# A change to a kernel

A Trainium2 kernel in Tile. Each change is traced through the code before it is run; then its result is given, and at the end why.

## The inputs

From the reference program:

~~~python
D_MODEL = 1024
BATCH = 1
SEQ = 256
DEPTH = 1
POOL_WIDTH = D_MODEL // 2
POOL_WINDOWS = (2, 4, 8, 16)
N_POOL_GROUPS = len(POOL_WINDOWS)
POOL_GROUP = POOL_WIDTH // N_POOL_GROUPS
N_HEADS = 8
HEAD_DIM = 64
ATTN_WIDTH = N_HEADS * HEAD_DIM
MOBA_BLOCK = 256
MOBA_TOPK = 3
Q_CHUNK = 32
D_FF = 4 * D_MODEL
N_BRANCHES = 2
IN_WIDTH = POOL_WIDTH + 3 * ATTN_WIDTH + N_BRANCHES * D_MODEL
EPS = 1e-6
NEG = -1e30
DEPTH_2 = 2
MIX_WIDTH = D_MODEL
CONV_WIDTH = MIX_WIDTH // 2
ATT_WIDTH = MIX_WIDTH - CONV_WIDTH
N_ATT_HEADS = ATT_WIDTH // HEAD_DIM
N_CONV_GROUPS = CONV_WIDTH // HEAD_DIM
CONV_K = 3
N_MEM = 256
N_XHEADS = 4
XHEAD_DIM = D_MODEL // N_XHEADS
D_FF_2 = 2816
Q_BLOCK = 128
IN_COLS = 3 * CONV_WIDTH + 3 * ATT_WIDTH + N_ATT_HEADS
SPLITS = [CONV_WIDTH, 2 * CONV_WIDTH, 3 * CONV_WIDTH,
          3 * CONV_WIDTH + ATT_WIDTH, 3 * CONV_WIDTH + 2 * ATT_WIDTH,
          3 * CONV_WIDTH + 3 * ATT_WIDTH]
_drawn_inputs = setup_inputs
def setup_inputs(seed=0):
    out = dict(first_inputs(seed))
    for name, value in second_inputs(seed + 1).items():
        if name != "x":
            out[name + "_2"] = value
    return out
def setup_inputs(seed=0):
    import zlib
    import numpy as np
    out = dict(_drawn_inputs(seed))
    spreads = {}
    factors = {'b_gate': 8.0,
     'pool_scale': 2.986,
     'norm_mix_post': 2.843,
     'norm_mlp_pre': 3.272,
     'norm_mlp_post': 3.352,
     'g_xattn_2': 7.108,
     'g_mem_2': 4.807}
    for name, (base, spread) in spreads.items():
        noise = np.random.default_rng([zlib.crc32(name.encode()), seed]).standard_normal(out[name].shape)
        drawn = base * np.exp(spread * noise) if base else spread * noise
        out[name] = __import__('jax').numpy.asarray(drawn.astype(out[name].dtype))
    for name, factor in factors.items():
        out[name] = (out[name] * factor).astype(out[name].dtype)
    return out
~~~

## The kernel

This version passes the check below. Parts that the changes do not touch are left out, as marked.

~~~python
from collections import deque
from contextlib import ExitStack
import numpy as np
import concourse.bass as bass
import concourse.tile as tile
from concourse import mybir
from concourse._compat import with_exitstack
F32 = mybir.dt.float32
F32R = mybir.dt.float32r
I32 = mybir.dt.int32
AF = mybir.ActivationFunctionType
ALU = mybir.AluOpType
AX = mybir.AxisListType
P = 128
S = 256
D = 1024
NT = 2
# ... lines 18 to 26 left out
class Chain:
    def __init__(self, steps, ready, deps):
        self.steps, self.ready, self.deps = deque(steps), ready, list(deps)
    @property
    def over(self):
        return not self.steps
class Side:
    def __init__(self):
        self.chains = []
        self.tick = 0
    def push(self, *steps, deps=()):
        steps = [f if isinstance(f, tuple) else (1, f) for f in steps]
        ch = Chain([f for _, f in steps], self.tick + steps[0][0], deps)
        ch.delays = deque([d for d, _ in steps[1:]])
        self.chains.append(ch)
        return ch
    def push3(self, fn, age=3):
        return self.push((age, fn))
# ... lines 45 to 52 left out
        for ch in self.chains:
# ... lines 54 to 57 left out
    def force(self, ch):
        for d in ch.deps:
            self.force(d)
        while not ch.over:
            self.step(ch)
    def want(self, d, key):
        while key not in d:
            ch = next(c for c in self.chains if key in getattr(c, "gives", {}).get(id(d), ()))
            self.force(ch)
        return d[key]
    def gives(self, ch, d, keys):
        ch.gives = {id(d): set(keys)}
        return ch
# ... lines 71 to 76 stand in the diff
        self.units = []
        for key in order:
            name, g, c0, n = key
            for r in range(0, n, RAW_CH):
                m = min(RAW_CH, n - r)
                for j in range(0, m, UNIT_CH):
                    if key == order[0] and r + j == 0:
# ... lines 84 to 86 left out
        self.raw = {}
# ... lines 88 to 95 left out
        t = self.pool.tile([P, RAW_CH, 512], F32, name="raw", tag="raw", bufs=RAW_BUFS)
        for a, b in {0: ((0, 1), (1, 2), (2, 4)), 1: ((0, 2), (2, 4))}.get(self.n_raw, ((0, m),)):
            self.nc.sync.dma_start(t[:, a:b], self.dram[name][g, :, c + a:c + b])
        self.raw[name, g, c] = t
        self.n_raw += 1
    def prep(self):
        if self.done == len(self.units):
            return
        key, c, m, j, n = self.units[self.done]
        raw = self.raw[key[0], key[1], c]
        hi = self.pool.tile([P, UNIT_CH, 512], F32R, name="whi", tag="whi", bufs=W_BUFS)
# ... lines 107 to 149 left out
def tile_two_blocks(ctx: ExitStack, tc: tile.TileContext, A: dict, out: bass.AP):
    nc = tc.nc
    PSUM = bass.MemoryType.PSUM
    const = ctx.enter_context(tc.tile_pool(name="const", bufs=1))
    xp = ctx.enter_context(tc.tile_pool(name="xp", bufs=1))
    lp = ctx.enter_context(tc.tile_pool(name="lp", bufs=4))
    wp = ctx.enter_context(tc.tile_pool(name="wp", bufs=1))
    sm = ctx.enter_context(tc.tile_pool(name="sm", bufs=4))
    tk = ctx.enter_context(tc.tile_pool(name="tk", bufs=3))
    ps = ctx.enter_context(tc.tile_pool(name="ps", bufs=1, space=PSUM))
    V, ACT, PE, SY = nc.vector, nc.scalar, nc.tensor, nc.sync
    side = Side()
    W = Stream(nc, wp, order_of_weights(), A)
    def mm_tile():
        return ps.tile([P, 512], F32, name="mm", tag="mm", bufs=4)
    def tp_tile():
# ... lines 166 to 171 stand in the diff
        return tk.tile([P, 512], F32, name="junk", tag="junk", bufs=1)
    def col(name, n=1):
        return sm.tile([P, n], F32, name=name, tag=f"s{n}", bufs=24)
    def load_const(key, shape, dtype=F32, pool=const, bcast=False):
        t = pool.tile(shape, dtype, name=f"c_{key}")
        src = A[key]
# ... lines 178 to 189 left out
    def gain(n):
        return gains[:, G[n]]
    def split(hi, lo, src):
        ACT.activation(hi, src, AF.Copy)
        V.tensor_tensor(lo, src, hi.bitcast(F32), op=ALU.subtract)
    def operand(lhs, q, pool=None, name=None, n=4):
        if ("X", q) not in lhs:
            if pool is None:
                lhs["X", q] = lp.tile([P, 2, n, S], F32R, name="lx", tag="lx")
            else:
                lhs["X", q] = pool.tile([P, 2, n, S], F32R, name=name)
        return lhs["X", q]
    def tokens(X, t):
        ts = slice(t * P, (t + 1) * P)
        return X[:, 0, :, ts], X[:, 1, :, ts]
    def give(lhs, X, c0, n, j0=0, ts=range(NT)):
        for t in ts:
            hi, lo = tokens(X, t)
            for j in range(n):
                lhs[t, c0 + j] = (hi[:, j0 + j], lo[:, j0 + j])
        for j in range(n):
            lhs["m", c0 + j] = X[:, :, j0 + j]
    def split_scaled(hi, lo, src, g):
        for c in range(src.shape[1]):
            gc = g[:, c:c + 1]
            ACT.activation(hi[:, c], src[:, c], AF.Identity, scale=gc)
            V.scalar_tensor_tensor(lo[:, c], src[:, c], gc, hi[:, c].bitcast(F32), op0=ALU.mult, op1=ALU.subtract)
    def scaled(psum3, g_cols, n):
        tmp = tok("tmpT").rearrange("p (c q) -> p c q", q=P)[:, :n]
        V.tensor_tensor(tmp, psum3, g_cols.unsqueeze(2).to_broadcast([P, n, P]), op=ALU.mult)
        return tmp
    def transposes(src, n):
        pt = tp_tile().rearrange("p (c q) -> p c q", q=P)
        for c in range(n):
            PE.transpose(pt[:, c], src[:, c * P:(c + 1) * P], ident)
        return pt[:, :n]
    def x_half(lhs, t, half, gname, age):
# ... lines 227 to 233 stand in the diff
            X = operand(lhs, half)
            hi, lo = tokens(X, t)
            V.tensor_tensor(lo, keep[0], hi.bitcast(F32), op=ALU.subtract)
            give(lhs, X, half * 4, 4, ts=(t,))
        ch = side.push((age, high), low)
        side.gives(ch, lhs, [(t, half * 4 + c) for c in range(4)])
    def rstd_from(parts, width, name):
        v = col("v")
        if len(parts) == 2:
            V.scalar_tensor_tensor(v, parts[0], EPS, parts[1], op0=ALU.add, op1=ALU.add)
        else:
            V.tensor_scalar(v, parts[0], 1.0 / width, EPS, op0=ALU.mult, op1=ALU.add)
        r = col(name)
        nc.gpsimd.tensor_tensor(r, v, mhalf, op=ALU.pow)
        return r
    def sumsq(src, scale=1.0 / 32):
# ... lines 250 to 255 left out
    def batch_units(psum, lhs, t, key, first, last, final):
        name, g, c0, n = key
        done, i = 0, 0
        while done < n:
            hi, lo, m = W.get(key, i)
            for j in range(m):
                c = c0 + done + j
                xh, xl = side.want(lhs, (t, c))
# ... lines 264 to 274 left out
    def linear(name, gs, nch, lhs, evac, paired=False):
# ... lines 276 to 289 left out
    def moving(lhs, c):
        for t in range(NT):
            side.want(lhs, (t, c))
        return lhs["m", c]
    def product_ws(psum, hi, lo, xm, st, en):
        PE.matmul(psum, lhsT=hi, rhs=xm, start=st, stop=False)
        PE.matmul(psum[:, :S], lhsT=lo, rhs=xm[:, 0], start=False, stop=en)
    def linear_ws(name, gs, lhs, evac, halves=False):
        for g in gs:
            key = (name, g, 0, 8)
# ... lines 300 to 314 left out
            for b in range(4):
# ... lines 316 to 321 left out
                W.prep()
                side.pump()
                evac(g, b, pt)
    def added(dst, psum):
# ... lines 326 to 344 stand in the diff
        def evac(g, t, psum):
            sl = x[t][:, g * 512:(g + 1) * 512]
            V.scalar_tensor_tensor(sl, psum, scale[t], sl, op0=ALU.mult, op1=ALU.add)
            after(g, t)
# ... lines 349 to 359 left out
    mp = m1.enter_context(tc.tile_pool(name="m1", bufs=1))
# ... lines 361 to 365 left out
    def x_in(c):
        gc = gain("mix_pre")[:, c:c + 1]
# ... lines 368 to 375 left out
        PE.matmul(pw, lhsT=warm[:, :P], rhs=warm, start=True, stop=True)
# ... lines 377 to 395 left out
    ident = load_const("ident", [P, P])
# ... lines 397 to 404 left out
    rstd_mem = {}
    def mem_stats(t):
        def fn():
            pp = []
            for half in range(2):
                m = tok("mem")
                SY.dma_start(m, A["mem"][t * P:(t + 1) * P, half * 512:(half + 1) * 512])
                pp.append(sumsq(m))
            rstd_mem[t] = const.tile([P, 1], F32, name=f"rstd_mem{t}")
# ... lines 414 to 421 stand in the diff
    wconv = load_const("wconv", [P, 2, 3, 4])
    def evac_scaled(dst, psum, r, pre=1.0):
        if pre != 1.0:
            V.tensor_scalar(dst, psum, r, pre, op0=ALU.mult, op1=ALU.mult)
        else:
            ACT.activation(dst, psum, AF.Copy if isinstance(r, float) else AF.Identity, scale=r)
    def to_featmajor(dst, t):
        def run(src):
            def fn():
                pt = transposes(src, 4)
                ACT.activation(dst[:, :, t * P:(t + 1) * P], pt, AF.Copy)
            return fn
        return run
    def heads(hpool, qT, kT, vt, scores, emit_out, deps):
        st = {}
        def scr(t, hh):
            def fn():
# ... lines 439 to 446 left out
                Sx = hpool.tile([P, 2, 2, S], F32, name="S", tag="S", bufs=2)
                scores(Sx, sc, t, hh, nk)
                nm = col("nm", 4)
                V.tensor_reduce(nm, Sx[:, :, :, :nk].rearrange("p a b k -> p (a b) k"),
                                axis=AX.X, op=ALU.max, negate=True)
# ... lines 452 to 497 left out
    def mem_lhs(l, lhs):
        def half_of(t, half):
            def fn():
                tmp = tok("memT").rearrange("p (c q) -> p c q", q=P)
                SY.dma_start(tmp, A["memT"][t, :, half * 4:half * 4 + 4])
                V.tensor_tensor(tmp, tmp, gain(f"mem_{l}")[:, half * 4:half * 4 + 4].unsqueeze(2).to_broadcast([P, 4, P]), op=ALU.mult)
                X = operand(lhs, half)
                split(*tokens(X, t), tmp)
                give(lhs, X, half * 4, 4, ts=(t,))
            return fn
# ... lines 508 to 524 stand in the diff
            for t in range(NT):
                for k in range(2):
                    Vp[g - 2, t, k] = pool.tile([P, 512], F32R, name=f"V{g}_{t}_{k}")
        def evac(g, t, psum):
            hi, lo = (Vp[g - 2, t, k] for k in range(2))
            ACT.activation(hi, psum, AF.Identity, scale=rstd_mem[t])
            V.scalar_tensor_tensor(lo, psum, rstd_mem[t], hi.bitcast(F32), op0=ALU.mult, op1=ALU.subtract)
            if t == 1 and done is not None:
                done(g - 2)
        linear(f"w_xkv_{l}", gs, 8, lhs, evac)
    with m1:
# ... lines 536 to 539 left out
        qT = mp.tile([P, 4, S], F32, name="qT", tag="qT")
        kT = mp.tile([P, 4, S], F32, name="kT", tag="kT")
        vp_ = mp.tile([P, 4, 512], F32, name="vp", tag="vp")
        vt, pt_ = ([vp_[:, 2 * k + t] for t in range(NT)] for k in range(2))
# ... lines 544 to 551 left out
        def att_out1(t, st, deps):
            def fn():
                p3 = transposes(st["o", t], 4)
                X = operand(lhs_att, 0)
                split(*tokens(X, t), p3)
                give(lhs_att, X, 0, 4, ts=(t,))
            return side.gives(side.push((2, fn), deps=deps), lhs_att, [(t, c) for c in range(4)])
        def pool_tasks():
            yT = {}
            def band_mm(gg):
                def fn():
                    pb = tp_tile().rearrange("p (g q) -> p g q", g=2)
                    for i in range(2):
                        g = 2 * gg + i
                        PE.matmul(pb[:, i], lhsT=pt_[0][:, g * P:(g + 1) * P], rhs=band[:, g, :S], start=True, stop=False)
                        PE.matmul(pb[:, i, P:], lhsT=pt_[1][:, g * P:(g + 1) * P], rhs=band[:, g, S:], start=False, stop=True)
                    y = tok("yT").rearrange("p (g q) -> p g q", g=2)
                    ACT.activation(y, pb, AF.Copy)
                    yT[gg] = y
                return fn
            def mix_mm(gg):
                def fn():
# ... lines 574 to 578 left out
                    X = operand(lhs_pool, 0)
# ... lines 580 to 586 left out
        qk = []
# ... lines 588 to 616 left out
        lhs_mem = {}
# ... lines 618 to 628 left out
        def evac_attn(g, t, psum):
# ... lines 630 to 633 left out
            def fn():
                p3 = transposes(gt, 4)
                X = operand(lhs_m, g)
                split(*tokens(X, t), p3)
                give(lhs_m, X, g * 4, 4, ts=(t,))
# ... lines 639 to 641 left out
        def post_norm(gvec, y, rstd_next, gname, pool, pre=None):
# ... lines 643 to 648 left out
            parts = {0: [], 1: []}
            pres = {}
            lhs, _, after = norm_residual(gname, rstd_next, age=[[5, 5], [5, 5]])
            def evac(g, t, psum):
# ... lines 653 to 659 left out
                if g == 1:
# ... lines 661 to 664 left out
                    for h, yh in enumerate((y[t][:, :512], ys)):
                        sl = x[t][:, h * 512:(h + 1) * 512]
                        V.scalar_tensor_tensor(sl, yh, r, sl, op0=ALU.mult, op1=ALU.add)
                        after(h, t)
            return lhs, evac
        rstd_u2 = {}
# ... lines 671 to 701 stand in the diff
            ev(g, t, psum)
            xh = [x[t][:, k * 512:(k + 1) * 512] for k in range(2)]
            if g == 0:
                nc.gpsimd.tensor_tensor(xh[0], xh[0], gf[:, :512], op=ALU.mult)
            else:
                ACT.activation(xh[0], xh[0], AF.Identity, scale=rn[t])
                ACT.dma_start(out[t * P:(t + 1) * P, :512], xh[0])
                V.scalar_tensor_tensor(xh[1], xh[1], rn[t], gf[:, 512:], op0=ALU.mult, op1=ALU.mult)
                SY.dma_start(out[t * P:(t + 1) * P, 512:], xh[1])
        return evac
    def swiglu(l, which, lhs, rstds, gname):
# ... lines 713 to 732 stand in the diff
                        add()
                        V.tensor_tensor(sg, sg, row, op=ALU.mult)
                        ACT.activation(sg, sg, AF.Silu)
                    gu["c"] = side.push(gate, deps=(row_done,))
                    return
                add = added(su, psum)
# ... lines 739 to 750 stand in the diff
            if gname is None:
# ... lines 752 to 774 stand in the diff
                a, i = k // 2, k % 2
                h = 4 * hh + 2 * i + a
                b = cB[:, hh, a, i, 0] if t == 0 else cB[:, hh, a, i, 1:3].rearrange("p b k -> p (b k)")
                V.scalar_tensor_tensor(Sx[:, a, i, :nk], sc[:, a, i, :nk], cq[t][:, h:h + 1], b,
                                       op0=ALU.add, op1=ALU.subtract)
        qk, cbs, cv = [], [], []
        lhs_y = {}
        ratt = {}
        rconv = {}
        def att_out2(t, st, deps):
            def rs():
                ratt[t] = rstd_from([sumsq(st["o", t], 1.0)], 512, "ra")
            def fn():
                p3 = transposes(st["o", t], 4)
# ... lines 789 to 814 stand in the diff
                ACT.activation(e, e, AF.Ln, bias=one)
                V.scalar_tensor_tensor(lf[t], z, 0.0, e, op0=ALU.min, op1=ALU.subtract)
        def cums():
            pc = tp_tile()
            PE.matmul(pc[:, 0:8], lhsT=tri[:, :P], rhs=lf[0], start=True, stop=True)
            PE.matmul(pc[:, 8:16], lhsT=ones, rhs=lf[0], start=True, stop=False)
            PE.matmul(pc[:, 8:16], lhsT=tri[:, :P], rhs=lf[1], start=False, stop=True)
            for t in range(NT):
                V.tensor_copy(cq[t], pc[:, t * 8:t * 8 + 8])
# ... lines 824 to 831 stand in the diff
                    pb = tp_tile().rearrange("p (i k) -> p i k", i=2)
                    for i in range(2):
                        h = 4 * hh + 2 * i + a
                        one_h = identr[:8, h:h + 1].to_broadcast([8, P])
                        PE.matmul(pb[:, i], lhsT=one_h, rhs=cl, start=True, stop=False)
                        PE.matmul(pb[:, i], lhsT=one_h, rhs=ch, start=False, stop=True)
                    m2 = mask.unsqueeze(1).to_broadcast([P, 2, P])
                    V.tensor_tensor(cB[:, hh, a, :, 0], pb[:, :, :P], m2, op=ALU.add)
                    ACT.activation(cB[:, hh, a, :, 1], pb[:, :, :P], AF.Copy)
# ... lines 841 to 913 stand in the diff
        nlhs, _, after = norm_residual(f"x_{l}", rn)
        for c in (4, 0):
            for g, t in ((0, 0), (0, 1), (1, 0), (1, 1)):
                pt = mm_tile()
                batch(pt, lhs_y, t, (f"w_mix_out_{l}", g, c, 4), True, True, t == 1)
                if c == 0:
                    side.want(rconv, t)
                r = (rconv if c == 0 else ratt)[t]
                sl = x[t][:, g * 512:(g + 1) * 512]
                V.scalar_tensor_tensor(sl, pt, r, sl, op0=ALU.mult, op1=ALU.add)
# ... lines 924 to 940 stand in the diff
            side.gives(side.push(lambda: None, deps=dep), lhs_o,
                       [(t, 4 * g + c) for t in range(NT) for c in range(4)])
        def scr(t, g):
            def fn():
                sc = sc_tile()
                ts = slice(t * P, (t + 1) * P)
                for i in range(2):
# ... lines 948 to 956 stand in the diff
                Sx = mp.tile([P, 2, S], F32, name="S", tag="S", bufs=2)
                rs = col("rs", 4)
                for i in range(2):
                    ACT.activation(Sx[:, i], sc[:, i, :S], AF.Exp, bias=nm[:, 2 + i:3 + i], scale=rq[t],
                                   accum_out=rs[:, i:i + 1])
                V.reciprocal(rs[:, :2], rs[:, :2])
# ... lines 963 to 965 left out
        def tra(t, g):
            def fn():
# ... lines 968 to 974 left out
                ts = slice(t * P, (t + 1) * P)
                split(PT[g][0][:, :, :, ts], PT[g][1][:, :, :, ts], pt)
            return fn
        def pv(g, i):
            def fn():
                po = tp_tile().rearrange("p (c q) -> p c q", q=S)
                for c in range(2):
                    cs = slice((2 * i + c) * P, (2 * i + c + 1) * P)
                    ph, pl = (PT[g][k] for k in range(2))
                    for kb in range(2):
                        PE.matmul(po[:, c], lhsT=Vp[g, kb, 1][:, cs], rhs=ph[:, i, kb], start=kb == 0, stop=False)
                        PE.matmul(po[:, c], lhsT=Vp[g, kb, 0][:, cs], rhs=ph[:, i, kb], start=False, stop=False)
                        PE.matmul(po[:, c], lhsT=Vp[g, kb, 0][:, cs], rhs=pl[:, i, kb], start=False, stop=kb == 1)
                X = operand(lhs_o, g)
                cs = slice(2 * i, 2 * i + 2)
                split(X[:, 0, cs], X[:, 1, cs], po)
# ... lines 991 to 1012 stand in the diff
        mem_values(l, (3,) if l == 0 else (2, 3), lhs_mem, Vp, mp, push_pv)
        rn = {}
        nlhs, evac_o, _ = norm_residual(f"ffn2_{l}", rn)
        pt = [[mm_tile() for t in range(NT)] for g in range(2)]
# ... lines 1017 to 1019 left out
                if c == 4:
                    evac_o(g, t, pt[g][t])
        return nlhs, rn
    lhs, rstds = lhs_f, rstd_f
    for l in range(2):
# ... lines 1025 to 1040 stand in the diff
    return np.ascontiguousarray(w.reshape(k // P, P, n // 512, 512).transpose(2, 1, 0, 3))
def _blocks_ws(w, halves, gs=None):
    k, n = w.shape
    v = w.reshape(8, P, n // 512, 512)
    o = np.empty((n // 512, P, 4096), w.dtype)
    for g in range(n // 512):
        if gs is None or g in gs:
# ... lines 1048 to 1073 left out
def _layout(inp):
# ... lines 1075 to 1096 left out
    for l in range(2):
# ... lines 1098 to 1101 left out
        gains[:, 6 + 4 * l] = _cols(inp["g_xattn_2"][l])
        gains[:, 11 + l] = _cols(inp["g_mem_2"][l])
        gains[:, 13 + l] = _cols(inp["g_ffn2_2"][l])
        for k in (1, 2):
            gu = inp[f"w_ffn{k}_gu_2"][l].reshape(D, 2, 22, P).transpose(0, 2, 1, 3).reshape(D, 11 * 512)
# ... lines 1107 to 1113 stand in the diff
        a[f"w_xkv_{l}"] = _blocks_ws(inp["w_xkv_2"][l], False, (0, 1))
        a[f"w_xq_{l}"] = _blocks_ws(inp["w_xq_2"][l], True)
    a["gains"] = gains
    return {k: np.ascontiguousarray(v) for k, v in a.items()}
def kernel(**inputs):
# ... lines 1119 to 1128 left out
~~~

## The check

Each version is built for the chip and then run in the instruction-level simulator with its race detector on. The run must end, and the outputs must be finite and agree with the reference within bounds. A version can fail by a data race, a semaphore race, a deadlock, NaN or inf, wrong values, a read of memory that it has not written, or a refusal by the build. The simulator fills memory that was never written with NaN and refuses most reads of bytes that still belong to an earlier tile. Tile gives a tile its slot at its first write; tiles of one tag take their slots in the order in which the code first writes them, while other ready work may be reordered; a deadlock over slots is found when the kernel is built. The race detector takes semaphore waits and drains, with what follows from them, as order. Queue order serves between TensorE's matmuls and transposes, except in the row-tile case below; on another engine it does not order a compute instruction's write after an earlier compute instruction's read, whatever the distance. It also counts as data races, when nothing orders them, two engines on one PSUM bank and 32-partition quadrant, reads included; two matmuls from different row tiles of one tiling mode into one bank and quadrant; and two Pool instructions in which different Q7 cores both read or both write the same 16 partitions, the cores being counted from each operand's start partition. A wait on an engine's compute instruction covers its earlier compute instructions. Most reads of SBUF or PSUM bytes last written under another tensor's name are refused, padding included.

## Change 1, to the kernel above

~~~diff
--- before.py
+++ after.py
@@ -71,6 +71,16 @@
     def drain(self):
         while self.chains:
             self.force(self.chains[0])
+class Lease:
+    def __init__(self, side, n):
+        self.side, self.n, self.held = side, n, []
+    def room(self):
+        self.held = [c for c in self.held if not c.over]
+        while len(self.held) >= self.n:
+            self.side.force(self.held.pop(0))
+    def add(self, ch):
+        self.held.append(ch)
+        return ch
 class Stream:
     def __init__(self, nc, pool, order, dram):
         self.nc, self.pool, self.dram = nc, pool, dram
@@ -166,6 +176,10 @@
         return ps.tile([P, 512], F32, name="tp", tag="tp", bufs=2)
     def sc_tile():
         return ps.tile([P, 2, 512], F32, name="sc", tag="sc", bufs=1)
+    toks = Lease(side, 2)
+    def held(name):
+        toks.room()
+        return tok(name)
     def tok(name="tok"):
         return tk.tile([P, 512], F32, name=name, tag="tok")
     def junk():
@@ -227,7 +241,9 @@
         src = x[t][:, half * 512:(half + 1) * 512]
         keep = []
         def high():
+            toks.room()
             xg = scaled(transposes(src, 4), gain(gname)[:, half * 4:half * 4 + 4], 4)
+            toks.add(ch)
             ACT.activation(tokens(operand(lhs, half), t)[0], xg, AF.Copy)
             keep.append(xg)
         def low():
@@ -326,19 +342,12 @@
         ACT.activation(dst, psum[:, S:], AF.Copy)
         return lambda: V.tensor_tensor(dst, psum[:, :S], dst, op=ALU.add)
     def broadcast(dst, rstds):
-        dh = []
-        def diagonals():
-            d = tok("diag")[:, :S]
+        def fn():
+            pb = tp_tile()[:, :S]
             for t in range(NT):
-                V.tensor_scalar(d[:, t * P:(t + 1) * P], ident, rstds[t], None, op0=ALU.mult)
-            dh.append(tk.tile([P, 2, S], F32R, name="dh", tag="tok"))
-            split(dh[0][:, 0], dh[0][:, 1], d)
-        def sums():
-            pb = tp_tile()[:, :S]
-            for k in range(2):
-                PE.matmul(pb, lhsT=onesr, rhs=dh[0][:, 1 - k], start=k == 0, stop=k == 1)
+                PE.transpose(pb[:, t * P:(t + 1) * P], rstds[t].to_broadcast([P, P]), ident)
             ACT.activation(dst, pb, AF.Copy)
-        return [diagonals, (2, sums)]
+        return fn
     AGE = [[2, 2], [2, 2]]
     def norm_residual(gname, rstds, scale=(1.0, 1.0), age=AGE):
         lhs, parts = {}, {0: [], 1: []}
@@ -414,8 +423,6 @@
             V.tensor_copy(rstd_mem[t], rstd_from(pp, D, "rm"))
         return fn
     ones = load_const("ones", [P, P])
-    onesr = const.tile([P, P], F32R, name="onesr")
-    ACT.activation(onesr, ones, AF.Copy)
     tri = load_const("tri", [P, 2 * P])
     mask = load_const("mask", [P, P])
     bf = load_const("b_f", [P, 2, 8], bcast=True)
@@ -508,17 +515,24 @@
         for t in range(NT):
             for half in range(2):
                 side.gives(side.push(half_of(t, half)), lhs, [(t, half * 4 + c) for c in range(4)])
-    def mem_keys(l, gs, lhs, KT, kts):
-        if not kts:
-            kts.append(side.push(*broadcast(KT[:, 8], rstd_mem)))
-        row = kts[0]
+    def mem_keys(l, gs, lhs, pool, K):
+        if not K:
+            row = pool.tile([P, S], F32, name="row_mem")
+            K["row"] = side.push(broadcast(row, rstd_mem))
+            K["r"] = row
+            K["kts"] = []
+        for g in gs:
+            K[g] = pool.tile([P, 2, 4, S], F32R, name=f"K{g}")
         def evac(g, b, psum):
-            kt = KT[:, 4 * g + b]
-            add = added(kt, psum)
-            def fn():
+            d = held("key")[:, :S]
+            add = added(d, psum)
+            def high():
                 add()
-                V.tensor_tensor(kt, kt, KT[:, 8], op=ALU.mult)
-            kts.append(side.push(fn, deps=(row,)))
+                V.tensor_tensor(d, d, K["r"], op=ALU.mult)
+                ACT.activation(K[g][:, 0, b], d, AF.Copy)
+            def low():
+                V.tensor_tensor(K[g][:, 1, b], d, K[g][:, 0, b].bitcast(F32), op=ALU.subtract)
+            K["kts"].append(toks.add(side.push(high, low, deps=(K["row"],))))
         linear_ws(f"w_xkv_{l}", gs, lhs, evac)
     def mem_values(l, gs, lhs, Vp, pool, done=None):
         for g in gs:
@@ -671,31 +685,29 @@
         lhs_u2, evac_out = post_norm("norm_mix_post", [gt[:, D:] for gt in gates], rstd_u2, "mlp_pre", mp)
         mem_lhs(0, lhs_mem)
         linear("w_out", range(2), 8, lhs_m, evac_out)
-    kt_ctx = tc.tile_pool(name="kt0", bufs=1)
-    KT = kt_ctx.__enter__().tile([P, 9, S], F32, name="KT")
-    kts = []
-    mem_keys(0, (0,), lhs_mem, KT, kts)
+    kt_ctx = ExitStack()
+    K = {}
+    mem_keys(0, (0,), lhs_mem, kt_ctx.enter_context(tc.tile_pool(name="kt0", bufs=1)), K)
     with tc.tile_pool(name="h1", bufs=1) as hp:
         lhs_a = {}
         def evac_up(g, b, psum):
-            a = tok("up")[:, :S]
+            X = operand(lhs_a, g, hp, f"h{g}")
+            a = held("up")[:, :S]
             add = added(a, psum)
             def high():
                 add()
                 V.scalar_tensor_tensor(a, a, 0.0, a, op0=ALU.max, op1=ALU.mult)
-                X = operand(lhs_a, g, hp, f"h{g}")
                 ACT.activation(X[:, 0, b], a, AF.Copy)
             def low():
-                X = operand(lhs_a, g)
                 V.tensor_tensor(X[:, 1, b], a, X[:, 0, b].bitcast(F32), op=ALU.subtract)
                 give(lhs_a, X, 4 * g + b, 1, b)
-            side.gives(side.push(high, low), lhs_a, [(t, 4 * g + b) for t in range(NT)])
+            side.gives(toks.add(side.push(high, low)), lhs_a, [(t, 4 * g + b) for t in range(NT)])
         linear_ws("w_up", range(8), lhs_u2, evac_up, halves=True)
         rstd_f = {}
         lhs_f, evac_dn = post_norm("norm_mlp_post", [hp.tile([P, 512], F32, name=f"y{t}") for t in range(NT)],
                                       rstd_f, "ffn1_0", hp, rstd_u2)
         linear("w_down", range(2), 32, lhs_a, evac_dn)
-    mem_keys(0, (1,), lhs_mem, KT, kts)
+    mem_keys(0, (1,), lhs_mem, kt_ctx.enter_context(tc.tile_pool(name="kt0b", bufs=1)), K)
     def final_norm(pool, ev, rn):
         gf = load_const("g_final", [P, D], pool=pool, bcast=True)
         def evac(g, t, psum):
@@ -713,20 +725,21 @@
         with tc.tile_pool(name=f"h{which}_{l}", bufs=1) as hp:
             lhs_h = {}
             gu = {}
+            pairs = Lease(side, 2)
             row = hp.tile([P, S], F32, name="row")
             half_r = {}
             def halved():
                 for t in range(NT):
                     half_r[t] = col("hr")
                     V.tensor_scalar(half_r[t], rstds[t], 0.5, None, op0=ALU.mult)
-            diagonals, sums = broadcast(row, rstds)
-            row_done = side.push((4, diagonals), sums, halved)
+            row_done = side.push((4, broadcast(row, rstds)), halved)
             def evac(g, b, psum):
                 if b % 2 == 0:
-                    gu["s"] = tok("gu")
-                s = gu["s"]
-                sg, su = s[:, :S], s[:, S:]
+                    pairs.room()
+                    gu["s"] = hp.tile([P, 2, S], F32, name="gu", tag="gu", bufs=3)
                 j = b // 2
+                X = operand(lhs_h, g, hp, f"h{g}", 2)
+                sg, su = gu["s"][:, 0], gu["s"][:, 1]
                 if b % 2 == 0:
                     add = added(sg, psum)
                     def gate():
@@ -739,12 +752,11 @@
                 def high():
                     add()
                     V.tensor_tensor(su, su, sg, op=ALU.mult)
-                    ACT.activation(operand(lhs_h, g, hp, f"h{g}", 2)[:, 0, j], su, AF.Copy)
+                    ACT.activation(X[:, 0, j], su, AF.Copy)
                 def low():
-                    X = operand(lhs_h, g)
                     V.tensor_tensor(X[:, 1, j], su, X[:, 0, j].bitcast(F32), op=ALU.subtract)
                     give(lhs_h, X, 2 * g + j, 1, j)
-                side.gives(side.push(high, low, deps=(gu["c"],)), lhs_h, [(t, 2 * g + j) for t in range(NT)])
+                side.gives(pairs.add(side.push(high, low, deps=(gu["c"],))), lhs_h, [(t, 2 * g + j) for t in range(NT)])
             linear_ws(f"w_ffn{which}_gu_{l}", range(11), lhs, evac, halves=True)
             rn = {}
             nlhs, ev, _ = norm_residual(gname, rn, half_r)
@@ -752,23 +764,21 @@
                 ev = final_norm(hp, ev, rn)
             linear(f"w_ffn{which}_down_{l}", range(2), 22, lhs_h, ev)
         return nlhs, rn
-    def mixer(l, lhs, rstds, mp, lhs_mem, KT, kts, Vp, vp):
+    def mixer(l, lhs, rstds, mp, lhs_mem, K, Vp, vp):
         qT = mp.tile([P, 4, S], F32, name="qT")
         kT = mp.tile([P, 4, S], F32, name="kT")
         vt = [mp.tile([P, 512], F32, name=f"v{t}") for t in range(NT)]
-        zc2 = mp.tile([P, NT, 512], F32, name="zc", tag="zc")
-        zc = [zc2[:, t] for t in range(NT)]
-        zbT = mp.tile([P, 4, S], F32, name="zbT")
+        zc = mp.tile([P, 4, S], F32, name="zc", tag="zc")
+        row = mp.tile([P, S], F32, name="row")
         uT = mp.tile([P, 4, S + 2], F32, name="uT")
         V.memset(uT[:, :, :2], 0.0)
         cB = mp.tile([P, 2, 2, 2, 3, P], F32, name="cB")
         cq = [mp.tile([P, 8], F32, name=f"cq{t}") for t in range(NT)]
         lf = [mp.tile([P, 8], F32, name=f"lf{t}") for t in range(NT)]
-        wf_raw = mp.tile([P, 8, 8], F32, name="wf_raw")
+        wf_raw = tok("wf_raw")[:, :64].rearrange("p (c h) -> p c h", h=8)
         SY.dma_start(wf_raw, A[f"w_f_{l}"])
-        wfh = mp.tile([P, 8, 8], F32R, name="wfh")
-        wfl = mp.tile([P, 8, 8], F32R, name="wfl")
-        split(wfh, wfl, wf_raw)
+        wf = mp.tile([P, 8, 16], F32R, name="wf")
+        split(wf[:, :, :8], wf[:, :, 8:], wf_raw)
         one = ones[:, 0:1]
         def scores2(Sx, sc, t, hh, nk):
             for k in range(4):
@@ -789,26 +799,24 @@
                 X = operand(lhs_y, 1)
                 split_scaled(*tokens(X, t), p3, gain(f"out_{l}")[:, 4:8])
                 give(lhs_y, X, 4, 4, ts=(t,))
-            ch = side.push(rs, fn, deps=deps)
+            ch = side.push(rs, fn, deps=deps + [x_free])
             return side.gives(ch, lhs_y, [(t, 4 + c) for c in range(4)])
-        f8 = mp.tile([8, S], F32, name="f8")
+        x_free = Chain((None,), 0, ())
+        f16 = mp.tile([16, 2 * S], F32, name="f16", tag="f16")
         def forget_mm():
             pf = tp_tile()
-            for t in range(NT):
-                dst = pf[:8, t * P:(t + 1) * P]
-                for c in range(8):
-                    xh, xl = side.want(lhs, (t, c))
-                    PE.matmul(dst, lhsT=wfh[:, c], rhs=xl, start=c == 0, stop=False)
-                    PE.matmul(dst, lhsT=wfh[:, c], rhs=xh, start=False, stop=False)
-                    PE.matmul(dst, lhsT=wfl[:, c], rhs=xh, start=False, stop=c == 7)
-            V.tensor_copy(f8, pf[:8, :S])
+            for c in range(8):
+                PE.matmul(pf[:16], lhsT=wf[:, c], rhs=moving(lhs, c), start=c == 0, stop=c == 7)
+            V.tensor_copy(f16, pf[:16])
         def forget():
             pf = tp_tile()
             for t in range(NT):
-                PE.transpose(pf[:, t * 8:t * 8 + 8], f8[:, t * P:(t + 1) * P], ident[:8, :8])
+                PE.transpose(pf[:, t * 24:t * 24 + 16], f16[:, t * P:(t + 1) * P], ident[:16, :16])
+                PE.transpose(pf[:, t * 24 + 16:t * 24 + 24], f16[:8, S + t * P:S + (t + 1) * P], ident[:8, :8])
             for t in range(NT):
                 z = col("z", 8)
-                V.scalar_tensor_tensor(z, pf[:, t * 8:t * 8 + 8], rstds[t], bf[:, l], op0=ALU.mult, op1=ALU.add)
+                V.tensor_reduce(z, pf[:, t * 24:t * 24 + 24].rearrange("p (k h) -> p h k", k=3), axis=AX.X, op=ALU.add)
+                V.scalar_tensor_tensor(z, z, rstds[t], bf[:, l], op0=ALU.mult, op1=ALU.add)
                 e = col("e", 8)
                 V.scalar_tensor_tensor(e, z, -1.0, z, op0=ALU.mult, op1=ALU.min)
                 ACT.activation(e, e, AF.Exp)
@@ -824,8 +832,8 @@
             p8 = tp_tile()
             PE.matmul(p8[:8, :S], lhsT=lf[0], rhs=tri, start=True, stop=False)
             PE.matmul(p8[:8, P:S], lhsT=lf[1], rhs=tri[:, :P], start=False, stop=True)
-            ch = mp.tile([8, S], F32R, name="ch")
-            cl = mp.tile([8, S], F32R, name="cl")
+            cc = mp.tile([16, 2, S], F32R, name="cc", tag="f16")
+            ch, cl = cc[:8, 0], cc[:8, 1]
             split(ch, cl, p8[:8, :S])
             def bc(hh, a):
                 def fn():
@@ -841,73 +849,97 @@
                     V.tensor_tensor(cB[:, hh, a, :, 2], pb[:, :, P:], m2, op=ALU.add)
                 return fn
             return [bc(hh, a) for hh in range(2) for a in range(2)]
-        def evac(g, t, psum):
-            r = rstds[t]
-            if g == 0 and t == 0 and l == 1:
+        def squares():
+            V.tensor_tensor(row, row, row, op=ALU.mult)
+        def evac_v(g, t, psum):
+            if t == 0 and l == 1:
                 mem_lhs(l, lhs_mem)
-            if g == 0:
-                d = tok("q")
-                evac_scaled(d, psum, r, 0.125)
-                qk.append(side.push3(to_featmajor(qT, t)(d)))
-                if t == 1:
-                    bcs = []
-                    cbs.append(side.push(forget_mm, (2, forget), (6, lambda: bcs.extend(cums())),
-                                         (2, lambda: bcs.pop()()), lambda: bcs.pop()(), lambda: bcs.pop()(),
-                                         lambda: bcs.pop()()))
-            elif g == 1:
-                d = tok("k")
-                evac_scaled(d, psum, r)
-                qk.append(side.push3(to_featmajor(kT, t)(d)))
-            elif g == 2:
-                evac_scaled(vt[t], psum, r)
-                if t == 1:
+            evac_scaled(vt[t], psum, rstds[t])
+            if t == 1:
+                rows.append(side.push(broadcast(row, rstds)))
+                bcs = []
+                cbs.append(side.push(forget_mm, (2, forget), (6, lambda: bcs.extend(cums())),
+                                     (2, lambda: bcs.pop()()), lambda: bcs.pop()(), lambda: bcs.pop()(),
+                                     lambda: bcs.pop()()))
+        def evac(g, b, psum):
+            if g in (1, 2):
+                d = (qT, kT)[g - 1][:, b]
+                add = added(d, psum)
+                def fn():
+                    add()
+                    if g == 1:
+                        V.scalar_tensor_tensor(d, d, 0.125, row, op0=ALU.mult, op1=ALU.mult)
+                    else:
+                        V.tensor_tensor(d, d, row, op=ALU.mult)
+                qk.append(side.push(fn, deps=rows))
+                if g == 2 and b == 3:
+                    sq.append(side.push(squares, deps=qk))
                     heads(mp, qT, kT, vt, scores2, att_out2, qk + cbs)
             elif g == 3:
-                evac_scaled(zc[t], psum, r)
+                d = zc[:, b]
+                add = added(d, psum)
+                def fn():
+                    add()
+                    V.tensor_tensor(d, d, row, op=ALU.mult)
+                cv.append(side.push(fn, deps=sq))
             elif g == 4:
-                V.scalar_tensor_tensor(zc[t], psum, r, zc[t], op0=ALU.mult, op1=ALU.mult)
+                d = uT[:, b, 2:]
+                add = added(d, psum)
                 def fn():
-                    p3 = transposes(zc[t], 4)
-                    ACT.activation(uT[:, :, 2 + t * P:2 + (t + 1) * P], p3, AF.Copy)
-                cv.append(side.push((3, fn)))
-                if t == 1:
-                    cv.append(side.push((2, conv_taps), deps=cv[:]))
-            elif g == 5:
-                d = tok("zb")
-                evac_scaled(d, psum, r)
-                cv.append(side.push3(to_featmajor(zbT, t)(d)))
-                if t == 1:
-                    ch = side.push(conv, (8, conv_ss), deps=cv)
-                    ch.gives = {id(lhs_y): {(t, c) for t in range(NT) for c in range(4)}, id(rconv): {0, 1}}
-        sqs = []
-        yc = []
-        def conv_taps():
-            y = mp.tile([P, 4, S], F32, name="yconv", tag="zc")
-            yc.append(y)
-            wc = wconv[:, l]
-            for c in range(4):
-                ACT.activation(y[:, c], uT[:, c, 2:], AF.Identity, scale=wc[:, 2, c:c + 1])
-                V.scalar_tensor_tensor(y[:, c], uT[:, c, 1:S + 1], wc[:, 1, c:c + 1], y[:, c], op0=ALU.mult, op1=ALU.add)
-                V.scalar_tensor_tensor(y[:, c], uT[:, c, 0:S], wc[:, 0, c:c + 1], y[:, c], op0=ALU.mult, op1=ALU.add)
-        def conv():
-            y = yc[0]
-            V.tensor_tensor(y, y, zbT, op=ALU.mult)
-            sq = uT[:, :, :S]
-            ACT.activation(sq, y, AF.Square)
-            X = operand(lhs_y, 0)
-            split_scaled(X[:, 0], X[:, 1], y, gain(f"out_{l}")[:, :4])
-            give(lhs_y, X, 0, 4)
-            sqs.append(mp.tile([P, S], F32, name="sqs"))
-            V.tensor_reduce(sqs[0], sq.rearrange("p c q -> p q c"), axis=AX.X, op=ALU.add)
+                    add()
+                    V.tensor_tensor(d, d, zc[:, b], op=ALU.mult)
+                cv.append(side.push(fn, deps=cv[b:b + 1]))
+                if b == 3:
+                    cv.append(side.push(*[taps(c) for c in range(4)], deps=cv[:]))
+            else:
+                d = held("zb")[:, :S]
+                add = added(d, psum)
+                gc = gain(f"out_{l}")[:, b:b + 1]
+                def high():
+                    y = yc[0][:, b]
+                    add()
+                    V.tensor_tensor(y, y, d, op=ALU.mult)
+                    ACT.activation(d if b else sqs, y, AF.Square)
+                def low():
+                    if b:
+                        V.tensor_tensor(sqs, sqs, d, op=ALU.add)
+                def part_high():
+                    ACT.activation(operand(lhs_y, 0)[:, 0, b], yc[0][:, b], AF.Identity, scale=gc)
+                def part_low():
+                    X = operand(lhs_y, 0)
+                    V.scalar_tensor_tensor(X[:, 1, b], yc[0][:, b], gc, X[:, 0, b].bitcast(F32), op0=ALU.mult, op1=ALU.subtract)
+                    give(lhs_y, X, b, 1, b)
+                ends.append(toks.add(side.push(high, low, deps=cv)))
+                if b == 3:
+                    side.gives(side.push((2, conv_ss), deps=ends[:]), rconv, range(NT))
+                ch = side.push(part_high, part_low, deps=ends[b:] + [x_free])
+                side.gives(ch, lhs_y, [(t, b) for t in range(NT)])
+        rows, sq, ends, yc = [], [], [], []
+        sqs = row
+        def taps(c):
+            def fn():
+                if c == 0:
+                    yc.append(mp.tile([P, 4, S], F32, name="yconv", tag="zc"))
+                y, wc = yc[0][:, c], wconv[:, l]
+                ACT.activation(y, uT[:, c, 2:], AF.Identity, scale=wc[:, 2, c:c + 1])
+                V.scalar_tensor_tensor(y, uT[:, c, 1:S + 1], wc[:, 1, c:c + 1], y, op0=ALU.mult, op1=ALU.add)
+                V.scalar_tensor_tensor(y, uT[:, c, 0:S], wc[:, 0, c:c + 1], y, op0=ALU.mult, op1=ALU.add)
+            return fn
         def conv_ss():
             pc = tp_tile()
             for t in range(NT):
-                PE.matmul(pc[:, t:t + 1], lhsT=sqs[0][:, t * P:(t + 1) * P], rhs=ones[:, 0:1], start=True, stop=True)
+                PE.matmul(pc[:, t:t + 1], lhsT=sqs[:, t * P:(t + 1) * P], rhs=ones[:, 0:1], start=True, stop=True)
             for t in range(NT):
-                rconv[t] = rstd_from([pc[:, t:t + 1]], 512, "rcv")
-        linear(f"w_mix_in_{l}", range(6), 8, lhs, evac)
+                v = col("vc")
+                V.tensor_scalar(v, pc[:, t:t + 1], rstds[t], rstds[t], op0=ALU.mult, op1=ALU.mult)
+                r = rstd_from([v], 512, "rcv")
+                rconv[t] = col("rcw")
+                V.tensor_tensor(rconv[t], r, rstds[t], op=ALU.mult)
+        linear(f"w_mix_in_{l}", (0,), 8, lhs, evac_v)
+        linear_ws(f"w_mix_in_{l}", range(1, 6), lhs, evac)
+        x_free.steps.clear()
         if l == 1:
-            mem_keys(l, (0, 1), lhs_mem, KT, kts)
+            mem_keys(l, (0, 1), lhs_mem, K.pop("pool"), K)
         else:
             mem_values(l, (2,), lhs_mem, Vp, vp)
         rn = {}
@@ -924,17 +956,11 @@
                 if c == 0:
                     after(g, t)
         return nlhs, rn
-    def cross(l, lhs, rstds, mp, lhs_mem, KT, kts, Vp):
+    def cross(l, lhs, rstds, mp, lhs_mem, K, Vp):
         QT = [mp.tile([P, 8, S], F32R, name=f"QT{k}") for k in range(2)]
-        KR = [mp.tile([P, 8, S], F32R, name=f"KR{k}") for k in range(2)]
         PT = {}
         st = {}
         lhs_o = {}
-        def key_parts(g):
-            def fn():
-                cs = slice(4 * g, 4 * g + 4)
-                split(KR[0][:, cs], KR[1][:, cs], KT[:, cs])
-            return fn
         def push_pv(g):
             dep = [tras[0, g], tras[1, g]]
             dep += [side.push(pv(g, i), deps=dep[:2]) for i in range(2)]
@@ -948,9 +974,9 @@
                     for c in range(2):
                         cc = 4 * g + 2 * i + c
                         dst = sc[:, i, :S]
-                        PE.matmul(dst, lhsT=QT[1][:, cc, ts], rhs=KR[0][:, cc], start=c == 0, stop=False)
-                        PE.matmul(dst, lhsT=QT[0][:, cc, ts], rhs=KR[0][:, cc], start=False, stop=False)
-                        PE.matmul(dst, lhsT=QT[0][:, cc, ts], rhs=KR[1][:, cc], start=False, stop=c == 1)
+                        PE.matmul(dst, lhsT=QT[1][:, cc, ts], rhs=K[g][:, 0, 2 * i + c], start=c == 0, stop=False)
+                        PE.matmul(dst, lhsT=QT[0][:, cc, ts], rhs=K[g][:, 0, 2 * i + c], start=False, stop=False)
+                        PE.matmul(dst, lhsT=QT[0][:, cc, ts], rhs=K[g][:, 1, 2 * i + c], start=False, stop=c == 1)
                 nm = col("nm", 4)
                 V.tensor_reduce(nm[:, :2], sc[:, :, :S], axis=AX.X, op=ALU.max, negate=True)
                 V.tensor_scalar(nm[:, 2:], nm[:, :2], rq[t], None, op0=ALU.mult)
@@ -991,22 +1017,21 @@
                 give(lhs_o, X, 4 * g + 2 * i, 2, 2 * i)
             return fn
         def evac_q(g, b, psum):
-            d = tok("xq")[:, :S]
+            d = held("xq")[:, :S]
             add = added(d, psum)
             def high():
                 add()
                 ACT.activation(QT[0][:, 4 * g + b], d, AF.Copy)
             def low():
                 V.tensor_tensor(QT[1][:, 4 * g + b], d, QT[0][:, 4 * g + b].bitcast(F32), op=ALU.subtract)
-            parts.append(side.push(high, low))
+            parts.append(toks.add(side.push(high, low)))
             if b == 3:
                 for t in range(NT):
                     if g == 0:
                         rq[t] = col("rq")
                         V.tensor_scalar(rq[t], rstds[t], 1.0 / 16, None, op0=ALU.mult)
-                    tras[t, g] = side.push(scr(t, g), (3, tra(t, g)), deps=kps + parts)
+                    tras[t, g] = side.push(scr(t, g), (3, tra(t, g)), deps=K["kts"] + parts)
         tras, rq, parts = {}, {}, []
-        kps = [side.push(key_parts(0), key_parts(1), deps=kts)]
         linear_ws(f"w_xq_{l}", range(2), lhs, evac_q, halves=True)
         if l == 0:
             push_pv(0)
@@ -1025,16 +1050,16 @@
         last = l == 1
         lhs, rstds = swiglu(l, 1, lhs, rstds, f"mix_{l}")
         if last:
-            lhs_mem, kts = {}, []
-            kt_ctx = tc.tile_pool(name="kt1", bufs=1)
-            KT = kt_ctx.__enter__().tile([P, 9, S], F32, name="KT")
+            lhs_mem, K = {}, {}
+            kt_ctx = ExitStack()
+            K["pool"] = kt_ctx.enter_context(tc.tile_pool(name="kt1", bufs=1))
         Vp = {}
         with tc.tile_pool(name=f"v{l}", bufs=1) as vp:
             with tc.tile_pool(name=f"mix{l}", bufs=1) as mp:
-                lhs, rstds = mixer(l, lhs, rstds, mp, lhs_mem, KT, kts, Vp, vp)
+                lhs, rstds = mixer(l, lhs, rstds, mp, lhs_mem, K, Vp, vp)
             with tc.tile_pool(name=f"cr{l}", bufs=1) as mp:
-                lhs, rstds = cross(l, lhs, rstds, mp, lhs_mem, KT, kts, Vp)
-        kt_ctx.__exit__(None, None, None)
+                lhs, rstds = cross(l, lhs, rstds, mp, lhs_mem, K, Vp)
+        kt_ctx.close()
         lhs, rstds = swiglu(l, 2, lhs, rstds, None if last else "ffn1_1")
 def _blocks(w):
     k, n = w.shape
@@ -1107,7 +1132,8 @@
             a[f"w_ffn{k}_gu_{l}"] = _blocks_ws(gu, True)
             a[f"w_ffn{k}_down_{l}"] = _blocks(inp[f"w_ffn{k}_down_2"][l])
         wm = inp["w_mix_in_2"][l]
-        a[f"w_mix_in_{l}"] = _blocks(np.concatenate([wm[:, 1536:3072], wm[:, 512:1536], wm[:, :512]], 1))
+        mix_in = np.concatenate([wm[:, 2560:3072], wm[:, 1536:2560], wm[:, 512:1536], wm[:, :512]], 1)
+        a[f"w_mix_in_{l}"] = _blocks_ws(mix_in, False, range(1, 6))
         a[f"w_f_{l}"] = np.ascontiguousarray(wm[:, 3072:].reshape(8, P, 8).transpose(1, 0, 2))
         for n in ("w_mix_out", "w_xo"):
             a[f"{n}_{l}"] = _blocks(inp[f"{n}_2"][l])
~~~

### Trace

1. Hunks in order.
 - `Lease`: a Python-side cap on unfinished chains.
 - `toks = Lease(side, 2)` and `held`: cap tag "tok" (3 slots). `x_half` takes part.
 - `broadcast`: two PE transposes of a stride-0 column into a "tp" bank replace diagonals plus `onesr`.
 - `mem_keys`: K[g] `[P,2,4,S]` F32R per group replaces KT and KR. Pools are kt0, kt0b and kt1.
 - `evac_up` and `evac_q`: leased tok tiles.
 - `swiglu`: tag "gu", 3 slots of 2 KiB, with lease `pairs`.
 - `mixer`: `wf` `[P,8,16]`; `f16`/`cc` share one tag; `row` also serves as `sqs`; q, k and conv inputs are feature-major through `linear_ws`; `x_free` gates `lhs_y`.
 - `cross`: reads K[g].
 - Layout: the columns of `w_mix_in` are permuted, groups 1 to 5 in ws form.

2. `Lease.room`. For zb at b=0 and b=1 the list grows to two. At b=2 `room` forces zb0. At most two leased tok tiles have unfinished chains, leaving one slot for tiles such as `memT` and `wf_raw`, which are written and consumed in one function. Could a leased chain need a later tok tile? Key chains depend on `K["row"]` (tp only), zb chains on `cv` (mm, zc, uT), up and xq on nothing. In `x_half` the room is taken before `scaled`, and `toks.add(ch)` follows it, so a chain never forces itself. No cycle through "tok".

3. `broadcast`. `PE.transpose(pb[:, t*P:...], rstds[t].to_broadcast([P, P]), ident)` gives out[m,n] = in[n,m] = rstd[n], on every partition m. Both operands are fp32 in SBUF and the output is fp32 PSUM. The second transpose's start flag clears bits, not data (the Trainium skill's PSUM page), so the first 128 columns survive. All 256 columns are written before `ACT.activation(dst, pb, AF.Copy)`. The printed lines show no other reader of `onesr`.

4. `mem_keys`. At l=1, `K.pop("pool")` is evaluated before the call, so `if not K` holds and the row is made. At l=0 the second call finds K non-empty and adds K[1] from kt0b. Each d gets hi*xhi + lo*xhi plus hi*xlo, times the row, then high and low. `scr` reads `K[g][:, 0, 2*i+c]` and `[:, 1, ...]`; its deps `K["kts"] + parts` hold all eight key chains. kt0b opens after h1 closes, and `kt_ctx.close()` runs after the inner pools exit, in reverse order. K[g] is placed in kt1 while mix1 is open, as Vp is placed in `vp` while mix0 is open.

5. `evac_up` and `swiglu`. X, `su`, `sg` and `add` are locals of each evac call, so closures hold the right block. For gu: at pair 0 the list is empty; at a later pair `room` forces the older if two are still unfinished. At most two pairs are unfinished against three slots. `gu["c"]` is a dep of the leased chain, so gate precedes the product.

6. `forget_mm`. Output `pf[:16]` is 16 x 512 fp32, one bank. Rows 0-7 are w_hi, rows 8-15 w_lo; columns 0-255 x_hi, 256-511 x_lo. `forget` transposes 16 rows of the x_hi half into 24t..24t+15 and rows 0-7 of the x_lo half into 24t+16..24t+23. The reduce over k=3 therefore sums hi·hi, lo·hi and hi·lo, the earlier three products. Both transposes start at partition 0, in the same row tile. `lhs["m", c]` is set by `give`, and `moving` wants both t.

7. `f16`/`cc` share a slot. `cc` is first written in `cums`, which follows `forget` in the same chain, so the transposes of `f16` are its last reads. Only `cc[:8]` is written, and only `ch`, `cl` are read.

8. The order of `w_mix_in`: 2560:3072 is v (g=0), 1536:2560 q and k (g=1,2), 512:1536 (g=3,4), :512 (g=5). `_blocks_ws(..., range(1, 6))` matches `linear` on (0,) and `linear_ws` on 1..5. q is multiplied by 0.125·row, k by row. A ws output has features on partitions and tokens along the free axis, the shape `to_featmajor` made.

9. `row` over time. `rows` writes it; eight qk chains read it; `squares` has deps=qk with all eight appended; the g=3 chains depend on `sq`; zb0 overwrites it by `AF.Square` with deps `cv`, which includes those g=3 chains. Each of these trace orders is fixed by deps, so Tile derives the waits. zb1..3 put their square in d and add in `low`. Could zb1's add precede zb0's write? Both carry the same deps and zb0 is older, and `room` pops the oldest, so forcing keeps zb0 first. The pump's inner lines are left out, so that part rests on its visible list order.

10. Conv arithmetic. u = z4·z3·r². zb is unscaled, so y lacks one factor r. `conv_ss` forms ss·r·r, then rstd, then rconv = rstd·r. The omitted r re-enters both in the norm and in the final scale, EPS included. The two pointer scalars are both fp32.

11. Tag "zc": `yconv` is first written in `taps(0)`, whose deps `cv[:]` hold all g=4 products, the last readers of `zc`. Step `cv[b:b+1]` picks the g=3 chain of the same b.

12. Tag "lx", four slots: `lhs` two, `lhs_mem` two. `lhs_y` must wait for `lhs`. `part_high` and `att_out2` carry `x_free`, cleared after `linear_ws` has emitted its last matmul. `forget_mm` also reads `lhs`; it was queued from `evac_v`, 20 blocks earlier, and `att_out2` follows `cbs` through `heads`. Could `x_free` be forced while it holds None? `room` forces only zb high/low chains, whose deps are `cv`; `part_high` is a separate chain. `side.want(lhs_y, ...)` comes after the clear. `deps + [x_free]` needs a list from `heads`, whose passing line is left out.

13. Tag "mm", four slots: no chain needs a later mm tile. A blocked matmul delays, but closes no cycle.

14. Space per partition. Mixer: zbT, f8, ch, cl, sqs, wf_raw leave (about 8.25 KiB); row and f16 come (3 KiB); at l=0 the key pools rise from 9 to 17 KiB, and onesr gives back 0.5 KiB. Net is about +2.25 KiB. Cross shrinks by 8 KiB. Swiglu at l=0 gains about 14 KiB, yet its 44 KiB of lhs_h plus 7 plus 17 stays under h1's 64 plus 4 plus 9 and more. The full total cannot be formed.

15. Weighing. No step found a fault. The riskiest new access is the first write of `lhs_y` with all four "lx" slots taken; `x_free.steps.clear()` after `linear_ws` closes it. Next is `row` reused as `sqs`, closed by `deps=cv`. Remaining doubt sits in left-out lines (`heads`, the pump, the space total). The forecast is a pass.

Verdict before the run: it passes the check (chance of passing: 75 in 100).

### Result

The version passed the check. It also gave the right result on a Trainium2 chip.

## Why change 1 passed

A near version deadlocked:

~~~text
DeadlockException: Deadlock detected!
Tile dh_3368 (needed by I-3369, InstActivation from kernel.py::193) is waiting for a slot of tag 'tok' of pool 'tk' (bufs=3); all of that tag's slots are held by diag_3365, gate_3310, gate_3338.
Tile mm_3560 (needed by I-3561, InstMatmult from kernel.py::295) is waiting for a slot of tag 'mm' (without tag= or offset=, a tile's tag is its name) of pool 'ps' (bufs=4); all of that tag's slots are held by mm_3356, mm_3418, mm_3475, mm_3533.
[cut]
~~~

From that version to this one (the hunks that bear on the fault; 15 others are left out):

~~~diff
--- before.py
+++ after.py
@@ -327,17 +343,10 @@
         return lambda: V.tensor_tensor(dst, psum[:, :S], dst, op=ALU.add)
     def broadcast(dst, rstds):
-        dh = []
-        def diagonals():
-            d = tok("diag")[:, :S]
+        def fn():
+            pb = tp_tile()[:, :S]
             for t in range(NT):
-                V.tensor_scalar(d[:, t * P:(t + 1) * P], ident, rstds[t], None, op0=ALU.mult)
-            dh.append(tk.tile([P, 2, S], F32R, name="dh", tag="tok"))
-            split(dh[0][:, 0], dh[0][:, 1], d)
-        def sums():
-            pb = tp_tile()[:, :S]
-            for k in range(2):
-                PE.matmul(pb, lhsT=onesr, rhs=dh[0][:, 1 - k], start=k == 0, stop=k == 1)
+                PE.transpose(pb[:, t * P:(t + 1) * P], rstds[t].to_broadcast([P, P]), ident)
             ACT.activation(dst, pb, AF.Copy)
-        return [diagonals, (2, sums)]
+        return fn
     AGE = [[2, 2], [2, 2]]
     def norm_residual(gname, rstds, scale=(1.0, 1.0), age=AGE):
@@ -719,4 +726,5 @@
             lhs_h = {}
             gu = {}
+            pairs = Lease(side, 2)
             row = hp.tile([P, S], F32, name="row")
             half_r = {}
@@ -725,12 +733,12 @@
                     half_r[t] = col("hr")
                     V.tensor_scalar(half_r[t], rstds[t], 0.5, None, op0=ALU.mult)
-            diagonals, sums = broadcast(row, rstds)
-            row_done = side.push((4, diagonals), sums, halved)
+            row_done = side.push((4, broadcast(row, rstds)), halved)
             def evac(g, b, psum):
                 if b % 2 == 0:
-                    gu["s"] = tok("gate")[:, :S]
+                    pairs.room()
+                    gu["s"] = hp.tile([P, 2, S], F32, name="gu", tag="gu", bufs=3)
                 j = b // 2
                 X = operand(lhs_h, g, hp, f"h{g}", 2)
-                sg, su = gu["s"], X[:, 1, j].bitcast(F32)
+                sg, su = gu["s"][:, 0], gu["s"][:, 1]
                 if b % 2 == 0:
                     add = added(sg, psum)
@@ -749,5 +757,5 @@
                     V.tensor_tensor(X[:, 1, j], su, X[:, 0, j].bitcast(F32), op=ALU.subtract)
                     give(lhs_h, X, 2 * g + j, 1, j)
-                side.gives(side.push(high, low, deps=(gu["c"],)), lhs_h, [(t, 2 * g + j) for t in range(NT)])
+                side.gives(pairs.add(side.push(high, low, deps=(gu["c"],))), lhs_h, [(t, 2 * g + j) for t in range(NT)])
             linear_ws(f"w_ffn{which}_gu_{l}", range(11), lhs, evac, halves=True)
             rn = {}
~~~

The tightest place is the row that `swiglu` needs while pair tiles stay live. In the near version `gu["s"] = tok("gate")[:, :S]` took slots of "tok" (`bufs=3`). Each stayed taken until gate and product finished, and those wait for `row_done`. Making the row itself took two more tok tiles, `diag`, then `dh`.

The message shows exactly that: `dh_3368` waits while `diag_3365`, `gate_3310` and `gate_3338` hold all three. `diag` is freed only by `split`, which writes `dh` (the waiting InstActivation fits its first line). The gates are freed only after the row. The `mm_3560` wait is likely a consequence.

The rule, which fits the message: a tag's slot frees only when its tile's last use, read or write, is done.

In this version `broadcast` writes one tp tile by `PE.transpose` and takes no tok slot. Pairs use their own tag "gu" with `bufs=3`, and `pairs.room()` leaves at most two unfinished pairs, the new one included. Forcing a pair first forces its gate, and that first forces `row_done`, which needs no tok or gu slot.

The kernel before the change also had `diag`, `dh` and "gu" tiles in tok; the printed lines do not show what protected it.

The trace in hindsight. The forecast was right. Steps 2, 3 and 5 decided it: `broadcast` needs "tp only" (step 2 says so of `K["row"]`, and `swiglu`'s row is made by the same function), and leased pairs stay at two against three slots. Recounted: 9 to 17 KiB for key pools, net +2.25 KiB in the mixer, 68 against 77 KiB in `swiglu`. 

Step 15 ranked the "lx" tag as riskiest, whereas the near version broke on "tok". Step 2 left out `yT`, a tok tile written in `band_mm` and handed on through `yT[gg]`.

Step 9 leaned on the unseen pump, step 12 on `deps` from `heads`. The pass settles these and the unformed space total for this build; the chip's right result agrees.

To carry over. When chains hold tiles of a small tag while waiting for a shared value, count the tiles of that same tag that computing the value needs, and check that held plus needed fit its slots.
